# A change to a kernel

A Trainium2 kernel in Tile. Each change is traced through the code before it is run; then its result is given, and at the end why.

## The inputs

From the reference program:

~~~python
D_MODEL = 1024
BATCH = 1
SEQ = 256
DEPTH = 1
MOBA_HEAD_DIM = 64
MOBA_HEADS = (D_MODEL // 2) // MOBA_HEAD_DIM
MOBA_WIDTH = MOBA_HEADS * MOBA_HEAD_DIM
MOBA_BLOCK = 256
MOBA_TOPK = 3
Q_BLOCK = 128
GLA_HEADS = 4
GLA_VAL_DIM = (D_MODEL // 2) // GLA_HEADS
GLA_KEY_DIM = GLA_VAL_DIM // 2
GLA_VWIDTH = GLA_HEADS * GLA_VAL_DIM
GLA_KWIDTH = GLA_HEADS * GLA_KEY_DIM
GLA_GATE_RANK = 16
GLA_GATE_TAU = 16.0
GLA_CHUNK = 64
MIX_WIDTH = MOBA_WIDTH + GLA_VWIDTH
IN_COLS = 3 * MOBA_WIDTH + 2 * GLA_KWIDTH + 2 * GLA_VWIDTH + GLA_GATE_RANK
D_FF = 256 * ((8 * D_MODEL // 3 + 255) // 256)
CONV_WIDTH = 3
ROPE_THETA = 10000.0
EPS = 1e-6
kernel_name = "hymba_moba_gla_convglu"
_drawn_inputs = setup_inputs
def setup_inputs(seed: int = 0) -> dict:
    key = jax.random.key(seed)
    ks = jax.random.split(key, 16)
    f32 = jnp.float32
    D, L = D_MODEL, DEPTH
    nrm = lambda k, shape, fan: jax.random.normal(k, shape, f32) * (fan ** -0.5)
    return {
        "x": jax.random.normal(ks[0], (BATCH, SEQ, D), f32),
        "attn_norm_g": 1.0 + 0.02 * jax.random.normal(ks[1], (L, D), f32),
        "w_in": nrm(ks[2], (L, D, IN_COLS), D),
        "w_gate_up": nrm(ks[3], (L, GLA_GATE_RANK, GLA_KWIDTH), GLA_GATE_RANK),
        "b_gate": 0.1 * jax.random.normal(ks[4], (L, GLA_KWIDTH), f32),
        "gla_norm_g": 1.0 + 0.02 * jax.random.normal(ks[5], (L, GLA_HEADS, GLA_VAL_DIM), f32),
        "w_out": nrm(ks[6], (L, MIX_WIDTH, D), MIX_WIDTH),
        "ffn_norm_g": 1.0 + 0.02 * jax.random.normal(ks[7], (L, D), f32),
        "w_ffn_up": nrm(ks[8], (L, D, 2 * D_FF), D),
        "conv_w": nrm(ks[9], (L, CONV_WIDTH, 2 * D_FF), CONV_WIDTH),
        "conv_b": 0.02 * jax.random.normal(ks[10], (L, 2 * D_FF), f32),
        "w_ffn_down": nrm(ks[11], (L, D_FF, D), D_FF),
        "final_norm_g": 1.0 + 0.02 * jax.random.normal(ks[12], (D,), f32),
    }
def setup_inputs(seed=0):
    import zlib
    import numpy as np
    out = dict(_drawn_inputs(seed))
    spreads = {}
    factors = {'attn_norm_g': 2.83,
     'b_gate': 3.184,
     'gla_norm_g': 6.462,
     'ffn_norm_g': 4.105,
     'conv_b': 4.192,
     'final_norm_g': 2.892}
    for name, (base, spread) in spreads.items():
        noise = np.random.default_rng([zlib.crc32(name.encode()), seed]).standard_normal(out[name].shape)
        drawn = base * np.exp(spread * noise) if base else spread * noise
        out[name] = __import__('jax').numpy.asarray(drawn.astype(out[name].dtype))
    for name, factor in factors.items():
        out[name] = (out[name] * factor).astype(out[name].dtype)
    return out
~~~

## The kernel

This version passes the check below.

~~~python
from contextlib import ExitStack
import numpy as np
import concourse.bass as bass
import concourse.tile as tile
from concourse import mybir
from concourse._compat import with_exitstack
F32 = mybir.dt.float32
F32R = mybir.dt.float32r
I32 = mybir.dt.int32
AF = mybir.ActivationFunctionType
ALU = mybir.AluOpType
D = 1024
S = 256
KT = 8
HM, HD = 8, 64
HG, DK, DV = 4, 64, 128
RANK = 16
WARM = 7
TAU = 16.0
DFF = 2816
NP = DFF // 128
EPS = 1e-6
NG = 256 + RANK + 256
LEVELS = [1, 2, 4, 8, 16, 32]
P_FG, P_BG, P_CW, P_CB = 0, 8, 10, 10 + 3 * 2 * NP
NPAR = P_CB + 2 * NP
@with_exitstack
def trunk_kernel(ctx: ExitStack, tc: tile.TileContext, xT_d, wG_d, w5_d, wo_d, up_d, dn_d,
                 par_d, gla_g_d, fin_g_d, wgu_d, cos_d, sin_d, causal_d, lvl_d, ident_d, out_d):
    nc = tc.nc
    V, A, T, DMA = nc.vector, nc.scalar, nc.tensor, nc.sync
    ctx.enter_context(tc.manual_schedule(engines={mybir.EngineType.PE}))
    const = ctx.enter_context(tc.tile_pool(name="const", bufs=1))
    ring = ctx.enter_context(tc.tile_pool(name="ring", bufs=1))
    main = ctx.enter_context(tc.tile_pool(name="main", bufs=1))
    ps_acc = ctx.enter_context(tc.tile_pool(name="ps_acc", bufs=4, space=bass.MemoryType.PSUM))
    ps_att = ctx.enter_context(tc.tile_pool(name="ps_att", bufs=4, space=bass.MemoryType.PSUM))
    def acc():
        return ps_acc.tile([128, 512], F32, name="acc")
    def att():
        return ps_att.tile([128, 512], F32, name="att")
    A.preload_act_table_set("natural_log_exp_and_others")
    par = const.tile([128, NPAR], F32, name="par")
    cos = const.tile([128, S], F32, name="cos")
    sin = const.tile([128, S], F32, name="sin")
    lvl = const.tile([128, len(LEVELS), 32], F32, name="lvl")
    ident = const.tile([128, 128], F32, name="ident")
    id64 = const.tile([128, 64], F32, name="id64")
    wgu = const.tile([RANK, 256], F32, name="wgu")
    ones = const.tile([128, 128], F32R, name="ones")
    eps = const.tile([128, 1], F32, name="eps")
    one = const.tile([128, 1], F32, name="one")
    nc.gpsimd.memset(one, 1.0)
    nc.gpsimd.memset(eps, EPS)
    warm = const.tile([128, 128], F32, name="warm", tag="warm")
    V.memset(warm, 0.0)
    V.tensor_scalar(ones, warm, 1.0, None, op0=ALU.add)
    wp = att()
    zero = nc.const_aps.tensor(0.0, (128, 128), F32)
    def warming(n, w):
        for _ in range(n):
            T.matmul(wp[:, :w], zero, zero[:, :w], start=True, stop=True)
    warming(WARM, 128)
    warming(1, 64)
    RAW, SPL = 4, 3
    class Slot:
        def __init__(self, src, n, pieces=1):
            self.src, self.n, self.piece = src, n, n // pieces
        def load(self):
            self.raw = ring.tile([128, 2048], F32, name="raw", bufs=RAW)
            for a in range(0, self.n, self.piece):
                DMA.dma_start(self.raw[:, a:a + self.piece], self.src[:, a:a + self.piece])
        def alloc(self):
            self.hi = ring.tile([128, 2048], F32R, name="hi", bufs=SPL)
            self.lo = ring.tile([128, 2048], F32R, name="lo", bufs=SPL)
        def split_hi(self, a, b):
            A.activation(self.hi[:, a:b], self.raw[:, a:b], AF.Copy)
        def split_lo(self, a, b):
            V.tensor_sub(self.lo[:, a:b], self.raw[:, a:b], self.hi[:, a:b])
            if b == self.n:
                load_next()
        def split(self, a, b):
            self.split_hi(a, b)
            self.split_lo(a, b)
        def view(self, w):
            k = self.n // w
            return (self.hi[:, :self.n].rearrange("p (k w) -> p k w", k=k),
                    self.lo[:, :self.n].rearrange("p (k w) -> p k w", k=k))
    def mm3(out, sh, sl, mh, ml, first, last, **kw):
        T.matmul(out, sh, mh, start=first, stop=False, **kw)
        T.matmul(out, sh, ml, start=False, stop=False, **kw)
        T.matmul(out, sl, mh, start=False, stop=last, **kw)
    steps = [(g, k) for k in range(2) for g in range(3)] + [(g, k) for g in range(3) for k in range(2, 8)]
    steps += [(g, k) for g in range(3, 6) for k in range(8)]
    slots = []
    for n in range(4):
        slots.append(Slot(wG_d[:, 2 * n:2 * n + 2, :].rearrange("p k w -> p (k w)"), 2 * NG))
        if n == 0:
            slots += [Slot(w5_d[g, 0][:, :1024], 1024, 2 - g) for g in range(2)]
    for g in range(2):
        slots += [Slot(w5_d[g, 0][:, 1024:], 1024), Slot(w5_d[g, 1], 2048, 2 - g)]
    for g in range(2, 5):
        for h in range(2):
            slots.append(Slot(w5_d[g, h], 2048))
    where = {}
    for k in range(KT):
        where[0, k] = (0, 3, 4, 5)[k // 2], k % 2
        for g in (1, 2):
            where[g, k] = ((g, k), (4 + 2 * g, k - 2), (5 + 2 * g, k - 4))[min(k // 2, 2)]
        for g in range(3, 6):
            where[g, k] = 10 + 2 * (g - 3) + k // 4, k % 4
    for kh in range(2):
        for jg in range(2):
            slots.append(Slot(wo_d[kh, jg], 2048))
    ups = []
    for i in range(NP):
        ups.append(Slot(up_d[i], 2048))
    items = slots + ups
    nload = [0]
    def load_next():
        if nload[0] < len(items):
            items[nload[0]].load()
            nload[0] += 1
    xg = main.tile([128, KT + KT * S], F32, name="xg")
    pag = xg[:, :KT]
    xT = xg[:, KT:].rearrange("p (k t) -> p k t", k=KT)
    ah = main.tile([128, KT, S], F32R, name="ah", tag="ah")
    al = main.tile([128, KT, S], F32R, name="al", tag="al")
    xsqs = main.tile([128, KT, S], F32, name="xsqs", tag="mh")
    ml = main.tile([128, KT, S], F32R, name="ml")
    rsx = main.tile([128, 8], F32, name="rsx")
    for n in range(3):
        slots[n].raw = ring.tile([128, 2048], F32, name="raw", bufs=RAW)
    def load_w(n, a, b):
        DMA.dma_start(slots[n].raw[:, a:b], slots[n].src[:, a:b])
    def load_x(k0, k1):
        a, b = (KT + S * k0 if k0 else 0), KT + S * k1
        DMA.dma_start(xg[:, a:b], xT_d[:, a:b])
    load_x(0, 1)
    load_w(0, 0, 272)
    load_w(0, 272, NG)
    load_w(1, 0, 512)
    load_w(2, 0, 512)
    load_x(1, 2)
    load_w(0, NG, 2 * NG)
    load_w(1, 512, 1024)
    load_w(2, 512, 1024)
    nload[0] = 3
    load_x(2, 4)
    load_next()
    load_x(4, 8)
    def xsplit(k):
        A.activation(ah[:, k], xT[:, k], AF.Copy, scale=pag[:, k:k + 1])
        V.scalar_tensor_tensor(al[:, k], xT[:, k], pag[:, k:k + 1], ah[:, k],
                               op0=ALU.mult, op1=ALU.subtract)
    def rsqrt_t(r, ss, n, tmp, between=lambda: None):
        v, t = tmp
        V.tensor_scalar(v, ss, 1.0 / n, EPS, op0=ALU.mult, op1=ALU.add)
        A.activation(t, ss, AF.Ln, scale=1.0 / n, bias=eps)
        A.activation(r, t, AF.Exp, scale=-0.5)
        between()
        V.tensor_mul(t, r, r)
        V.scalar_tensor_tensor(t, t, -0.5, v, op0=ALU.mult, op1=ALU.mult)
        V.scalar_tensor_tensor(r, t, 1.5, r, op0=ALU.add, op1=ALU.mult)
    ap_ = ctx.enter_context(ExitStack())
    at = ap_.enter_context(tc.tile_pool(name="attn", bufs=1))
    gqk = at.tile([128, 2, NG], F32, name="gqk")
    gT = at.tile([128, 2, 2, S], F32, name="gT")
    gqT, gkT = gT[:, 0], gT[:, 1]
    gB = at.tile([128, 2, 2, 2, 128], F32, name="gB", tag="gr")
    gk1 = at.tile([128, 2, S], F32, name="gk1")
    q1 = at.tile([128, 256], F32, name="q1")
    dec = [at.tile([128, 512 >> i], F32, name=f"dec{i}") for i in range(7)]
    q128 = at.tile([128, 2, 64], F32, name="q128")
    k128 = at.tile([128, 2, 64], F32, name="k128")
    ATd = at.tile([128, 8, 64], F32, name="ATd")
    AT = at.tile([128, 8, 128], F32, name="ATf")
    AT01 = at.tile([128, 4, 128], F32, name="AT01")
    wgs = at.tile([128, 256], F32R, name="wgs")
    lrs = at.tile([128, 2, 8, RANK], F32R, name="lrs")
    lrT = at.tile([128, S], F32R, name="lrT")
    nc.gpsimd.memset(AT[64:128, :, 0:64], 0.0)
    nc.gpsimd.memset(wgs.bitcast(F32), 0.0)
    nc.gpsimd.memset(lrs.bitcast(F32), 0.0)
    mqT = at.tile([128, 4, S], F32, name="mqT")
    mkT = at.tile([128, 4, S], F32, name="mkT")
    mv = at.tile([128, 2, 512], F32, name="mv")
    gv = at.tile([128, 2, 512], F32, name="gv")
    glag = at.tile([128, 512], F32, name="glag")
    sm = at.tile([128, 64], F32, name="sm")
    causal = at.tile([128, 384], F32, name="causal")
    def rstd(tt):
        return rsx[:, tt:tt + 1]
    st = {}
    HALVES = (slice(0, 64), slice(64, 128))
    def xsq(n):
        A.activation(xsqs[:, 2 * n:2 * n + 2], xT[:, 2 * n:2 * n + 2], AF.Square)
    def xadd(n):
        V.tensor_add(xsqs[:, 0:2], xsqs[:, 0:2], xsqs[:, 2 * n:2 * n + 2])
    def xsum():
        s1 = at.tile([128, S], F32, name="s1")
        V.tensor_add(s1, xsqs[:, 0], xsqs[:, 1])
        st["s1"] = s1
        st["mh"] = main.tile([128, KT, S], F32R, name="mh", tag="mh")
    def xnorm(between):
        p = st["G"][0][1][:, 256:258]
        for tt in range(2):
            T.matmul(p[:, tt:tt + 1], st["s1"][:, tt * 128:(tt + 1) * 128], one,
                     start=True, stop=True)
        rsqrt_t(rsx[:, 0:2], p, D, (rsx[:, 4:6], rsx[:, 6:8]), between)
    def xrow():
        p = att()
        for tt in range(2):
            T.matmul(p[:, tt * 128:(tt + 1) * 128], rstd(tt).to_broadcast([128, 128]), ident,
                     is_transpose=True, start=True, stop=True)
        for t in (cos, sin):
            V.tensor_mul(t, t, p[:, :S])
    def g_evac(n):
        c0, c1 = ((0, 272), (272, 528))[n]
        for tt in range(2):
            A.activation(gqk[:, tt, c0:c1], st["G"][tt][n][:, :c1 - c0], AF.Copy, scale=rstd(tt))
    def g_wgs_hi():
        for i in range(2):
            A.activation(wgs[32 * i:32 * i + RANK], wgu, AF.Copy)
    def g_wgs_lo():
        for i in range(2, 4):
            V.tensor_sub(wgs[32 * i:32 * i + RANK], wgu, wgs[0:RANK])
    def g_lr_split():
        lr = gqk[:, :, None, 256:272].to_broadcast([128, 2, 2, RANK])
        l4 = lrs.rearrange("p a (n two z) r -> p a n two z r", two=2, z=2)[:, :, :, :, 0]
        V.tensor_copy(l4[:, :, :, 0], lr)
        V.tensor_sub(l4[:, :, :, 1], lr, l4[:, :, :, 0])
    def g_transpose_lr():
        p = att()
        for tt in range(2):
            T.transpose(p[:, tt * 128:(tt + 1) * 128].bitcast(F32R), lrs[:, tt].rearrange("p n r -> p (n r)"), identr)
        A.activation(lrT, p[:, :S], AF.Copy)
    def g_blocks():
        for w, o in enumerate((0, 272)):
            V.transpose(gB[:, w].rearrange("p r a f -> p a r f"),
                        gqk[:, :, o:o + 256].rearrange("p a (r f) -> p a r f", r=2))
    def g_turn():
        src = gB.rearrange("p w r a f -> p (w r a) f")
        dst = gT.rearrange("p w r (a t) -> p (w r a) t", a=2)
        for b in range(4):
            for q, c in ((DMA, 0), (nc.gpsimd, 1), (DMA, 2), (nc.gpsimd, 3)):
                q.dma_start(dst[32 * b:32 * b + 32, :, 32 * c:32 * c + 32], src[32 * c:32 * c + 32, :, 32 * b:32 * b + 32])
    def g_keep1():
        A.activation(gk1.rearrange("p a t -> p (a t)"), gkf, AF.Copy)
    def g_diag():
        dgp = at.tile([128, 2, 256], F32, name="e", bufs=2)
        V.tensor_mul(dgp, gqk[:, :, 0:256], gqk[:, :, 272:528])
        V.tensor_add(id64, ident[:, 0:64], ident[:, 64:128])
        dg = at.tile([128, 2, 2, 2], F32, name="dg")
        for tt in range(2):
            V.tensor_reduce(dg[:, :, tt, :], dgp[:, tt].rearrange("p (a h d) -> p a h d", a=2, h=2),
                            axis=mybir.AxisListType.X, op=ALU.add)
        st["dg"] = dg.rearrange("p a b c -> p (a b c)")
    def g_diag2(i0):
        for i in range(i0, i0 + 4):
            A.activation(ATd[:, i], id64, AF.Copy, scale=st["dg"][:, i:i + 1])
    def g_gate_mm():
        st["z"] = [att()[:, :S] for _ in range(2)]
        for pr in range(2):
            T.matmul(st["z"][pr], wgs[:, pr * 128:(pr + 1) * 128], lrT, start=True, stop=True)
    def g_gate():
        z = st["z"]
        e = at.tile([128, 512], F32, name="e", bufs=2)
        mn = at.tile([128, 512], F32, name="d")
        for pr in range(2):
            b = par[:, P_BG + pr:P_BG + pr + 1]
            A.activation(e[:, pr * S:(pr + 1) * S], z[pr], AF.Abs, bias=b)
            V.tensor_scalar(mn[:, pr * S:(pr + 1) * S], z[pr], b, 0.0, op0=ALU.add, op1=ALU.min)
        A.activation(e, e, AF.Exp, scale=-1.0)
        A.activation(e, e, AF.Ln, bias=1.0)
        st["mn"], st["ln"] = mn, e
    def g_decay():
        V.tensor_sub(st["mn"], st["mn"], st["ln"])
        A.activation(dec[0], st["mn"], AF.Exp, scale=1.0 / TAU)
    gqf = gqT.rearrange("p a t -> p (a t)")
    gkf = gkT.rearrange("p a t -> p (a t)")
    def two(x, b):
        return x.rearrange("p (n two b) -> p n two b", two=2, b=b)
    def lvl_u(l):
        b = LEVELS[l]
        if l == 0:
            V.tensor_mul(q1, two(gqf, 1)[:, :, 1, 0], two(dec[0], 1)[:, :, 1, 0])
            V.tensor_mul(two(gqf, 1)[:, :, 0, 0], two(gqf, 1)[:, :, 0, 0], two(dec[0], 1)[:, :, 0, 0])
            return
        c = b // 2
        dc = two(dec[l - 1], 1)
        n = 512 // b
        q = q1.rearrange("p (n c) -> p n c", c=1) if l == 1 else two(gqf, c)[:, :, 1]
        V.tensor_mul(two(gqf, c)[:, :, 1], q, dc[:, :, 0].to_broadcast([128, n, c]))
        V.tensor_mul(two(gkf, c)[:, :, 0], two(gkf, c)[:, :, 0], dc[:, :, 1].to_broadcast([128, n, c]))
        V.tensor_mul(dec[l], dc[:, :, 0, 0], dc[:, :, 1, 0])
    def lvl_u64():
        c = 32
        dc = two(dec[5], 1)
        V.tensor_mul(two(gqf, c)[:, :, 1], two(gqf, c)[:, :, 1], dc[:, :, 0].to_broadcast([128, 8, c]))
        V.tensor_mul(two(gkf, c)[:, :, 0], two(gkf, c)[:, :, 0], dc[:, :, 1].to_broadcast([128, 8, c]))
        V.tensor_mul(dec[6], dc[:, :, 0, 0], dc[:, :, 1, 0])
        d6 = dec[6].rearrange("p (a b c) -> p a b c", a=2, b=2)
        V.tensor_mul(q128, gqT[:, :, 192:256], d6[:, :, 1, 0:1].to_broadcast([128, 2, 64]))
        V.tensor_mul(k128, gkT[:, :, 0:64], d6[:, :, 0, 1:2].to_broadcast([128, 2, 64]))
    def keep(l):
        return (q1, gk1.rearrange("p a t -> p (a t)")) if l == 0 else (st["s1"], dec[0])
    def lvl_keep():
        q, k = keep(1)
        A.activation(q.rearrange("p (n b) -> p n b", b=2), two(gqf, 2)[:, :, 1], AF.Copy)
        A.activation(k, gkf, AF.Copy)
    def lvl_c(l, p, c):
        b = LEVELS[l]
        for g in range(4):
            for j in range(2):
                for h in range(2):
                    ps = slice(64 * h, 64 * h + 64)
                    a = g * 128 + 64 * j
                    if l < 2:
                        q, k = keep(l)
                        q = q[ps, a // 2:a // 2 + 32]
                    else:
                        q, k = two(gqf[ps, a:a + 64], b)[:, :, 1], gkf
                    T.matmul(p[h][64 * j:64 * j + 64, c + 32 * g:c + 32 * g + 32], k[ps, a:a + 64], q,
                             start=True, stop=True)
        st["lv", l] = (p, c)
    def lvl_d_(l):
        b = LEVELS[l]
        p, c = st["lv", l]
        n = 32 // b
        for h in range(2):
            o = ATd.rearrange("p (g h) (n two b) -> p g h n two b", h=2, two=2, b=b)[:, :, h, :, 1, :]
            m = lvl[:, l].bitcast(I32).rearrange("p (n b) -> p n b", b=b)[:, None].to_broadcast([128, 4, n, b])
            V.copy_predicated(o, m, p[h][:, c:c + 128].rearrange("p (g n b) -> p g n b", g=4, b=b))
    def lvl_first():
        p = [att() for _ in range(2)]
        for l in range(2):
            lvl_c(l, p, 128 * l)
    def lvl_join():
        A.activation(AT[64:128, :, 64:128], ATd[64:128], AF.Copy)
        A.activation(AT[0:64, :, 0:64], ATd[0:64], AF.Copy)
    def lvl_last():
        p = [att() for _ in range(2)]
        for g in range(4):
            for h in range(2):
                ps = slice(64 * h, 64 * h + 64)
                c = 64 * (g % 2)
                T.matmul(p[h][HALVES[g // 2], c:c + 64], gkf[ps, g * 128:g * 128 + 64],
                         gqf[ps, g * 128 + 64:(g + 1) * 128], start=True, stop=True)
        for pr in range(2):
            for t, q in enumerate((gqT[:, pr, 128:192], q128[:, pr])):
                for j, k in enumerate((k128[:, pr], gkT[:, pr, 64:128])):
                    for h in range(2):
                        ps = slice(64 * h, 64 * h + 64)
                        c = 128 + pr * 128 + 64 * t
                        T.matmul(p[h][64 * j:64 * j + 64, c:c + 64], k[ps], q[ps], start=True, stop=True)
        st["last"] = p
    def lvl_last_d():
        for h in range(2):
            p = st["last"][h]
            for a in range(2):
                A.activation(AT.rearrange("p (a g h) t -> p a g h t", a=2, h=2)[0:64, a, :, h, 64:128],
                             p[HALVES[a], 0:128].rearrange("p (g t) -> p g t", g=2), AF.Copy)
            A.activation(AT01.rearrange("p (a h) t -> p a h t", h=2)[:, :, h],
                         p[:, 128:384].rearrange("p (a t) -> p a t", a=2), AF.Copy)
    def gv_evac(tt):
        if tt == 0:
            V.tensor_scalar(rsx[:, 2:4], rsx[:, 0:2], DK ** -0.5, None, op0=ALU.mult)
        A.activation(gv[:, tt], st["gv"][tt], AF.Copy, scale=rsx[:, 2 + tt:3 + tt])
    def gr_evac(tt):
        if tt == 0:
            st["gr"] = at.tile([128, 2, 512], F32, name="gr", tag="gr")
        A.activation(st["gr"][:, tt], st["r"][tt], AF.Silu, scale=rstd(tt))
    def g_av(tt):
        p = att()
        for h in range(HG):
            pr, hh = divmod(h, 2)
            o = p[:, h * DV:(h + 1) * DV]
            vs = slice(h * DV, (h + 1) * DV)
            if tt == 1:
                T.matmul(o, AT01[:, pr * 2 + hh], gv[:, 0, vs], start=True, stop=False)
            i = (pr * 2 + tt) * 2 + hh
            T.matmul(o, AT[:, i], gv[:, tt, vs], start=(tt == 0), stop=True)
        st["o", tt] = p
    def g_norm(tt):
        p = st["o", tt]
        c = 16 * tt
        jk = at.tile([128, 512], F32, name="e", bufs=2)
        for h in range(HG):
            A.activation(jk[:, h * DV:(h + 1) * DV], p[:, h * DV:(h + 1) * DV], AF.Square,
                         accum_out=sm[:, c + h:c + h + 1])
        rsqrt_t(sm[:, c + 4:c + 8], sm[:, c:c + 4], DV, (sm[:, c + 8:c + 12], sm[:, c + 12:c + 16]))
        y = at.tile([128, 512], F32, name="y", tag="qs", bufs=2)
        for h in range(HG):
            hs = slice(h * DV, (h + 1) * DV)
            V.scalar_tensor_tensor(y[:, hs], p[:, hs], sm[:, c + 4 + h:c + 5 + h], glag[:, hs],
                                   op0=ALU.mult, op1=ALU.mult)
        st["y", tt] = y
    def g_tail():
        for tt in range(2):
            g_norm(tt)
        for tt in range(2):
            gr_evac(tt)
            g_gated(tt)
    def g_gated(tt):
        y = st["y", tt]
        V.tensor_mul(y, y, st["gr"][:, tt])
    def g_out():
        p = [att() for _ in range(2)]
        for tt in range(2):
            for h in range(HG):
                for r, rs in enumerate(HALVES):
                    c = 64 * (HG * tt + h)
                    T.transpose(p[r][:, c:c + 64], st["y", tt][rs, h * 128:(h + 1) * 128], ident[rs, rs])
        for r, rs in enumerate(HALVES):
            pv = p[r].rearrange("p (a h t) -> p a h t", a=2, h=HG)
            hi, lo = (x[:, 4:8].rearrange("p h (a t) -> p a h t", a=2)[:, :, :, rs] for x in (st["mh"], ml))
            A.activation(hi, pv, AF.Copy)
            V.tensor_sub(lo, pv, hi)
    def rope_a(which, n):
        qs = at.tile([128, 512], F32, name="qs", bufs=2)
        for i in range(4):
            a, b = 32 * i, 32 * (i ^ 1)
            A.activation(qs[a:a + 32], st["qk"[which]][n][b:b + 32], AF.Copy)
        st["rope", which, n] = qs.rearrange("p (a t) -> p a t", a=2)
    def rope_b(which, n):
        qs = st["rope", which, n]
        o = (mqT, mkT)[which][:, 2 * n:2 * n + 2]
        p = st["qk"[which]][n].rearrange("p (a t) -> p a t", a=2)
        V.tensor_tensor(o, p, cos[:, None, :].to_broadcast([128, 2, S]), op=ALU.mult)
        V.tensor_tensor(qs, qs, sin[:, None, :].to_broadcast([128, 2, S]), op=ALU.mult)
        V.tensor_add(o, o, qs)
    def mv_evac(tt):
        A.activation(mv[:, tt], st["v"][tt], AF.Copy, scale=rstd(tt))
    def m_scores(pr):
        p = [att() for _ in range(2)]
        lvl_c(pr + 2, p, 384)
        for j, qb, c in ((0, 3, 64), (1, 2, 128), (0, 0, 0), (1, 1, 0)):
            n = 64 * (qb + 1)
            for hh in range(2):
                ps = slice(64 * hh, 64 * hh + 64)
                T.matmul(p[hh][64 * j:64 * j + 64, c:c + n], mqT[ps, pr, 64 * qb:64 * qb + 64], mkT[ps, pr, 0:n],
                         start=True, stop=True)
        for hh in range(2):
            st["s", 2 * pr + hh] = p[hh]
    def masks():
        DMA.dma_start(causal[:, 0:128], causal_d[:, 128:256])
        nc.gpsimd.memset(causal[:, 128:320], 0.0)
        nc.gpsimd.memset(causal[64:128, 128:192], -1e30)
        for rs in HALVES:
            nc.gpsimd.tensor_copy(causal[rs, 320:384], causal[rs, rs])
    pes = [at.tile([128, 448], F32, name=f"pe{i}") for i in range(4)]
    for pe in pes:
        nc.gpsimd.memset(pe[64:128, 384:448], 0.0)
    def m_max(h):
        p, pe = st["s", h], pes[h % 4]
        mx = at.tile([128, 8], F32, name="mx", bufs=4)
        for i, (a, b, c) in enumerate(((0, 128, 0), (64, 320, 128))):
            V.tensor_tensor_reduce(pe[:, c:c + b - a], p[:, a:b], causal[:, c:c + b - a], -(HD ** -0.5), 3e38,
                                   ALU.add, ALU.min, mx[:, i:i + 1])
        st["mx", h] = mx
    def m_exp(h):
        pe, mx = pes[h % 4], st["mx", h]
        for i, (a, b) in enumerate(((0, 128), (128, 384))):
            A.activation(pe[:, a:b], pe[:, a:b], AF.Exp, bias=mx[:, i:i + 1], scale=-1.0,
                         accum_out=mx[:, 4 + i:5 + i])
        st["pe", h] = pe
    def m_div(h):
        mx, pe = st["mx", h], st["pe", h]
        V.reciprocal(mx[:, 6:8], mx[:, 4:6])
        A.activation(pe[:, 0:128], pe[:, 0:128], AF.Copy, scale=mx[:, 6:7])
        V.tensor_scalar(pe[:, 128:384], pe[:, 128:384], mx[:, 7:8], None, op0=ALU.mult)
    def m_pt(pr):
        p = [att() for _ in range(2)]
        for h in range(2):
            for c in range(3):
                for r, rs in enumerate(HALVES):
                    a = c * 128 + 64 * (r and c > 0)
                    T.transpose(p[r][:, (3 * h + c) * 64:(3 * h + c) * 64 + 64],
                                st["pe", 2 * pr + h][rs, a:a + 128], ident[rs, rs])
        pt = at.tile([128, 2, 384], F32, name="pt", bufs=4)
        for r in range(2):
            o = pt.rearrange("p h (c t) -> p h c t", c=3)
            i = p[r][:, :384].rearrange("p (h c t) -> p h c t", h=2, c=3)
            A.activation(o[:, :, 0, HALVES[r]], i[:, :, 0], AF.Copy)
            A.activation(o[:, :, 1:, HALVES[1 - r]], i[:, :, 1:], AF.Copy)
        st["pt", pr] = pt
    def m_av(n):
        p = att()
        for pr in (2 * n, 2 * n + 1):
            c = S * (pr % 2)
            for hh in range(2):
                h = 2 * pr + hh
                pt = st["pt", pr][:, hh]
                r = slice(64 * hh, 64 * hh + 64)
                vs = slice(64 * h, 64 * h + 64)
                T.matmul(p[r, c:c + S], mv[:, 0, vs], pt[:, 0:256], start=True, stop=False, skip_group_check=True)
                T.matmul(p[r, c + 128:c + 256], mv[:, 1, vs], pt[:, 256:384],
                         start=False, stop=True, skip_group_check=True)
        mh = st["mh"]
        pv = p.rearrange("p (a t) -> p a t", a=2)
        A.activation(mh[:, 2 * n:2 * n + 2], pv, AF.Copy)
        V.tensor_sub(ml[:, 2 * n:2 * n + 2], pv, mh[:, 2 * n:2 * n + 2])
    plan = {}
    def on(q, f, *a):
        plan.setdefault(q, []).append((f, a))
    def hi(n, *ps):
        for p in ps:
            if p == 0:
                slots[n].alloc()
            slots[n].split_hi(1024 * p, 1024 * p + 1024)
    def lo(n, *ps):
        for p in ps:
            slots[n].split_lo(1024 * p, 1024 * p + 1024)
    def do(*fs):
        for f, *a in fs:
            f(*a)
    for q, f in (
            (2, lambda: do((xsplit, 6), (xsplit, 7), (xsq, 3), (galloc, 6), (ghi, 6), (glo, 6), (ghi, 7), (glo, 7))),
            (4, lambda: do((xadd, 3), (xsum,), (hi, 6, 0), (lo, 6, 0), (g_wgs_hi,), (hi, 7, 0))),
            (12, lambda: do((xnorm, lambda: slots[7].split_lo(0, 512)), (lambda: slots[7].split_lo(512, 1024),), (g_evac, 0), (g_lr_split,), (g_evac, 1), (g_blocks,), (g_turn,), (hi, 7, 1), (lo, 7, 1), (g_wgs_lo,))),
            (12.5, lambda: do((DMA.dma_start, lvl, lvl_d), (masks,))),
            (13.5, lambda: do((hi, 8, 0))),
            (14.5, lambda: do((g_transpose_lr,), (xrow,), (lo, 8, 0), (g_diag,))),
            (16.5, lambda: do((g_gate_mm,), (g_gate,), (hi, 9, 0), (g_decay,), (lo, 9, 0), (hi, 9, 1), (lo, 9, 1))),
            (18, lambda: do((rope_a, 0, 0), (rope_b, 0, 0), (hi, 10, 0), (lo, 10, 0), (rope_a, 0, 1), (rope_b, 0, 1), (hi, 10, 1), (lo, 10, 1))),
            (20, lambda: do((g_keep1,), (lvl_u, 0), (hi, 11, 0), (lo, 11, 0), (lvl_u, 1), (hi, 11, 1), (lvl_keep,), (DMA.dma_start, glag, gla_g_d))),
            (24, lambda: do((lvl_u, 2), (rope_a, 1, 0), (rope_b, 1, 0), (lo, 11, 1), (rope_a, 1, 1), (rope_b, 1, 1), (hi, 12, 0), (lo, 12, 0), (g_diag2, 0), (g_diag2, 4))),
            (29, lambda: do((hi, 12, 1), (lvl_first,), (m_scores, 0), (m_max, 0), (m_exp, 0), (m_max, 1), (m_exp, 1), (lvl_d_, 0), (lvl_d_, 1), (lvl_u, 3), (m_div, 0), (m_div, 1), (lvl_d_, 2), (lo, 12, 1), (hi, 13, 0), (lo, 13, 0))),
            (33.5, lambda: do((hi, 13, 1), (m_scores, 1), (m_pt, 0), (m_max, 2), (m_exp, 2), (m_max, 3), (m_exp, 3), (lvl_u, 4), (m_div, 2), (m_div, 3), (lo, 13, 1), (lvl_d_, 3), (mv_evac, 0), (mv_evac, 1), (hi, 14, 0), (lo, 14, 0))),
            (36.5, lambda: do((hi, 14, 1), (m_scores, 2), (m_pt, 1), (m_max, 4), (m_exp, 4), (m_max, 5), (m_exp, 5), (lvl_u, 5), (m_div, 4), (m_div, 5), (lo, 14, 1), (lvl_d_, 4))),
            (37, lambda: do((hi, 15, 0), (lo, 15, 0))),
            (40, lambda: do((hi, 15, 1), (m_scores, 3), (m_pt, 2), (m_max, 6), (m_exp, 6), (m_max, 7), (m_exp, 7), (lvl_u64,), (lvl_d_, 5), (m_div, 6), (m_div, 7), (lvl_join,), (lo, 15, 1))),
            (41, lambda: do((gv_evac, 0), (gv_evac, 1), (hi, 16, 0), (lo, 16, 0))),
            (42, lambda: do((hi, 16, 1), (lo, 16, 1))),
            (45.5, lambda: do((m_pt, 3), (lvl_last,), (lvl_last_d,), (m_av, 0), (m_av, 1), (g_av, 0), (g_av, 1), (hi, 17, 0), (lo, 17, 0), (hi, 17, 1), (lo, 17, 1))),
            (48, lambda: do((g_tail,), (hi, 18, 0), (lo, 18, 0), (hi, 18, 1), (lo, 18, 1))),
            (51, lambda: do((g_out,),)),
            (52, lambda: do((A.preload_act_table_set, "abs_reciprocal_sqrt_and_small"), (hi, 19, 0), (lo, 19, 0), (hi, 19, 1), (lo, 19, 1)))):
        on(q, f)
    ctx.enter_context(tc.manual_schedule(engines={mybir.EngineType.Activation, mybir.EngineType.DVE}))
    def galloc(k):
        if k % 2 == 0:
            slots[where[0, k][0]].alloc()
    def ghi(k):
        slots[where[0, k][0]].split_hi(NG * (k % 2), NG * (k % 2) + NG)
    def glo(k):
        slots[where[0, k][0]].split_lo(NG * (k % 2), NG * (k % 2) + NG)
    slots[0].alloc()
    V.tensor_copy(slots[0].hi[:, :272], slots[0].raw[:, :272])
    xsplit(0)
    slots[0].split_hi(272, NG)
    slots[0].split_lo(0, 272)
    slots[0].split_lo(272, NG)
    slots[1].alloc()
    slots[1].split(0, 256)
    slots[1].split(256, 512)
    slots[2].alloc()
    slots[2].split(0, 512)
    xsplit(1)
    slots[0].split(NG, NG + 272)
    slots[0].split(NG + 272, 2 * NG)
    slots[1].split(512, 1024)
    xsq(0)
    slots[2].split(512, 1024)
    for dst, src in ((ident, ident_d), (cos, cos_d), (sin, sin_d), (par, par_d), (wgu, wgu_d)):
        DMA.dma_start(dst, src)
    identr = const.tile([128, 128], F32R, name="identr", tag="warm")
    nc.gpsimd.tensor_copy(identr, ident)
    for k in (2, 4):
        xsplit(k)
        xsplit(k + 1)
        if k > 2:
            xsq(k // 2)
        galloc(k)
        ghi(k)
        glo(k)
        ghi(k + 1)
        glo(k + 1)
        if k == 2:
            xsq(k // 2)
        xadd(k // 2)
    def emit(q):
        for f, a in plan.get(q, []):
            f(*a)
    names = ["G", "q", "k", "v", "gv", "r"]
    for q, (g, k) in enumerate(steps):
        emit(q)
        if k == 0:
            if g == 0:
                st["G"] = [(att(), att()) for _ in range(2)]
            else:
                st[names[g]] = [acc() for _ in range(2)]
        n, kk = where[g, k]
        h_, l_ = slots[n].view(512 if g else NG)
        if g in (1, 2):
            for pr in range(4):
                if pr == 2:
                    emit(q + 0.5)
                cs = slice(pr * 128, pr * 128 + 128)
                o = st[names[g]][pr // 2][:, (pr % 2) * S:(pr % 2 + 1) * S]
                if q < 6:
                    for i, x in enumerate((ah, al)):
                        T.matmul(o, h_[:, kk, cs], x[:, k], start=k == 0 and pr % 2 == 0 and i == 0, stop=False,
                                 skip_group_check=True)
                    continue
                mm3(o, h_[:, kk, cs], l_[:, kk, cs],
                    ah[:, k], al[:, k], k == 0 and pr % 2 == 0, k == KT - 1, skip_group_check=True)
            if q < 6:
                for pr in range(4):
                    T.matmul(st[names[g]][pr // 2][:, (pr % 2) * S:(pr % 2 + 1) * S],
                             l_[:, kk, pr * 128:pr * 128 + 128], ah[:, k], start=False, stop=False,
                             skip_group_check=True)
            continue
        if g == 0:
            for i, (mov, sta) in enumerate(((h_, ah), (h_, al), (l_, ah))):
                if i == 1:
                    emit(q + 0.5)
                for c, (c0, c1) in enumerate(((0, 272), (272, 528))):
                    for tt in range(2):
                        T.matmul(st["G"][tt][c][:, :c1 - c0], sta[:, k, tt * 128:(tt + 1) * 128],
                                 mov[:, kk, c0:c1], start=k == 0 and i == 0, stop=k == KT - 1 and i == 2)
            continue
        for tt in range(2):
            if tt:
                emit(q + 0.5)
            sh = ah[:, k, tt * 128:(tt + 1) * 128]
            sl = al[:, k, tt * 128:(tt + 1) * 128]
            mm3(st[names[g]][tt], sh, sl, h_[:, kk], l_[:, kk], k == 0, k == KT - 1)
    hh_ = main.tile([128, KT, S], F32R, name="hh", tag="ah")
    hl_ = main.tile([128, KT, S], F32R, name="hl", tag="al")
    wacc = [acc() for _ in range(4)]
    def hsum(n):
        V.tensor_add(sqs[:, 0:2], sqs[:, 0:2], sqs[:, n:n + 2])
    for q in range(48, 64):
        ph, j = divmod(q - 48, 8)
        emit(q)
        if q == 56:
            ctx.enter_context(tc.manual_schedule())
        o = wacc[j % 4][:, (j // 4) * S:(j // 4 + 1) * S]
        h_, l_ = slots[16 + 2 * ph + j // 4].view(512)
        cs = slice((j % 4) * 128, (j % 4 + 1) * 128)
        for kk in range(4):
            if kk == 2:
                emit(q + 0.5)
            k = 4 * ph + kk
            mm3(o, h_[:, kk, cs], l_[:, kk, cs], st["mh"][:, k], ml[:, k],
                ph == 0 and kk == 0 and j < 4, ph == 1 and kk == 3, skip_group_check=True)
        if ph == 1:
            if j == 0:
                ap_.close()
                ff = ctx.enter_context(tc.tile_pool(name="ffn", bufs=1, reuse_waits="tile"))
                sqs = ff.tile([128, KT, S], F32, name="sqs", tag="big")
            if j % 4 == 0:
                ups[j // 4].alloc()
            hT = xT
            piece = (j % 4 * 512, j % 4 * 512 + 512) if j < 6 else None
            if piece:
                ups[j // 4].split_hi(*piece)
            V.tensor_add(hT[:, j], o, xT[:, j])
            A.activation(hh_[:, j], hT[:, j], AF.Copy, scale=par[:, P_FG + j:P_FG + j + 1])
            if piece:
                ups[j // 4].split_lo(*piece)
            V.scalar_tensor_tensor(hl_[:, j], hT[:, j], par[:, P_FG + j:P_FG + j + 1], hh_[:, j],
                                   op0=ALU.mult, op1=ALU.subtract)
            if j in (4, 6):
                hsum(j - 2)
            A.activation(sqs[:, j], hT[:, j], AF.Square)
    downs = {}
    def dload(i):
        d = ff.tile([128, D], F32, name="draw", bufs=3)
        DMA.dma_start(d, dn_d[i])
        downs[i] = [d]
    def dhi(i):
        hi = ff.tile([128, D], F32R, name="dhi", bufs=4)
        lo = ff.tile([128, D], F32R, name="dlo", bufs=4)
        A.activation(hi, downs[i][0], AF.Copy)
        downs[i] += [hi, lo]
    def dlo(i):
        d, hi, lo = downs[i]
        V.tensor_sub(lo, d, hi)
    finb = ff.tile([128, D], F32, name="finb")
    rb = ff.tile([128, S], F32, name="rb")
    us = [ff.tile([128, 2, S + 2], F32, name=f"us{i}") for i in range(3)]
    for u in us:
        nc.gpsimd.memset(u[:, :, 0:2], 0.0)
    def ffn_stat():
        p = acc()[:, :S]
        T.matmul(p, ones, s1h, start=True, stop=False)
        T.matmul(p, ones, s1l, start=False, stop=True)
        r, t = sqs[:, 3], sqs[:, 4]
        A.activation(r, p, AF.Abs_reciprocal_sqrt, scale=1.0 / D, bias=eps)
        A.activation(t, r, AF.Square)
        A.preload_act_table_set("silu_and_others")
        V.scalar_tensor_tensor(t, p, D * EPS, t, op0=ALU.add, op1=ALU.mult)
        V.tensor_scalar(t, t, -0.5 / D, 1.5, op0=ALU.mult, op1=ALU.add)
        V.tensor_mul(rb, t, r)
    upo, cv, gg = {}, {}, {}
    SPLIT_BANKS = (0, NP - 1)
    def up_alloc(i):
        if i in SPLIT_BANKS:
            upo[i] = [att()[:, :S], att()[:, :S]]
        else:
            p = att()
            upo[i] = [p[:, :S], p[:, S:], p]
    def up_mm(i, half, ks):
        h_, l_ = ups[i].view(256)
        cs = slice(half * 128, half * 128 + 128)
        for k in ks:
            mm3(upo[i][half], h_[:, k, cs], l_[:, k, cs], hh_[:, k], hl_[:, k], k == 0, k == KT - 1)
    def conv_u(i, a):
        u = us[i % 3]
        if a is None:
            V.tensor_tensor(u[:, :, 2:], upo[i][2].rearrange("p (a t) -> p a t", a=2),
                            rb[:, None, :].to_broadcast([128, 2, S]), op=ALU.mult)
        else:
            V.tensor_mul(u[:, a, 2:], upo[i][a], rb)
    def conv_a(i, a):
        u = us[i % 3]
        if i not in cv:
            cv[i] = ff.tile([128, 2, S], F32, name="c", bufs=3)
        m = a * NP + i
        A.activation(cv[i][:, a], u[:, a, 2:], AF.Identity, bias=par[:, P_CB + m:P_CB + m + 1],
                     scale=par[:, P_CW + 2 * 2 * NP + m:P_CW + 2 * 2 * NP + m + 1])
    def conv_b(i, a):
        c, u = cv[i], us[i % 3]
        m = a * NP + i
        for w in (1, 0):
            wc = P_CW + w * 2 * NP + m
            V.scalar_tensor_tensor(c[:, a], u[:, a, w:w + S], par[:, wc:wc + 1], c[:, a],
                                   op0=ALU.mult, op1=ALU.add)
        if a == 0:
            A.activation(c[:, 0], c[:, 0], AF.Silu)
    def gate_hi(i):
        c = cv[i]
        V.tensor_mul(c[:, 0], c[:, 0], c[:, 1])
        gh = ff.tile([128, S], F32R, name="gh", bufs=4)
        gl = ff.tile([128, S], F32R, name="gl", bufs=4)
        A.activation(gh, c[:, 0], AF.Copy)
        gg[i] = (gh, gl)
    def gate_lo(i):
        gh, gl = gg[i]
        V.tensor_sub(gl, cv[i][:, 0], gh)
    EDGES = ((0, 512, 1024), (0, 384, 768, 1024))
    BANKS = (2, 3)
    dacc = {}
    def part(x, tt, n):
        return x[:, EDGES[tt][n]:EDGES[tt][n + 1]]
    def down_mm(i, tt, n):
        gh, gl = gg[i]
        _, hi, lo = downs[i]
        ts = slice(tt * 128, (tt + 1) * 128)
        if i == 0:
            dacc[tt, n] = (acc() if n < 2 else att())[:, :EDGES[tt][n + 1] - EDGES[tt][n]]
        mm3(dacc[tt, n], gh[:, ts], gl[:, ts], part(hi, tt, n), part(lo, tt, n), i == 0, i == NP - 1,
            skip_group_check=True)
    hN = xg[:, KT:].rearrange("p (a d) -> p a d", a=2)
    def blocks(n):
        if n == 0:
            st["hB"] = ff.tile([128, 2, KT, 128], F32, name="hB", tag="big")
        V.transpose(st["hB"][:, :, 2 * n:2 * n + 2].rearrange("p a k t -> p k a t"),
                    hT[:, 2 * n:2 * n + 2].rearrange("p k (a t) -> p k a t", a=2))
    def to_rows(b):
        src = st["hB"].rearrange("p a k t -> p (a k) t")
        dst = hN.rearrange("p a (k b f) -> p (a k) b f", k=KT, b=4)
        for c in range(4):
            DMA.dma_start(dst[32 * c:32 * c + 32, :, b], src[32 * b:32 * b + 32, :, 32 * c:32 * c + 32])
    def residual(tt, n):
        V.tensor_add(dacc[tt, n], dacc[tt, n], part(hN[:, tt], tt, n))
    DOWN = [(tt, n) for tt in range(2) for n in range(BANKS[tt])]
    def hi(n, p):
        if p == 0:
            ups[n].alloc()
        ups[n].split_hi(1024 * p, 1024 * p + 1024)
    def lo(n, p):
        ups[n].split_lo(1024 * p, 1024 * p + 1024)
    def conv_bb(i):
        conv_b(i, 0)
        conv_b(i, 1)
    def ids(i):
        conv_a(i, 0)
        conv_a(i, 1)
    up_alloc(0)
    for ks in (range(KT - 1), (KT - 1,)):
        for half in range(2):
            up_mm(0, half, ks)
    dload(0)
    ups[1].split_hi(1024, 2048)
    hi(2, 0)
    hsum(6)
    s1 = ff.tile([128, S], F32, name="s1")
    V.tensor_add(s1, sqs[:, 0], sqs[:, 1])
    s1h, s1l = (ff.tile([128, S], F32R, name=n, bufs=4) for n in ("gh", "gl"))
    V.tensor_copy(s1h, s1)
    V.tensor_sub(s1l, s1, s1h)
    ups[1].split_lo(1024, 2048)
    hi(2, 1)
    lo(2, 0)
    lo(2, 1)
    dload(1)
    DMA.dma_start(finb, fin_g_d)
    up_alloc(1)
    up_mm(1, 0, range(KT))
    hi(3, 0)
    lo(3, 0)
    hi(3, 1)
    lo(3, 1)
    ffn_stat()
    up_mm(1, 1, range(KT))
    conv_u(0, 0)
    conv_u(0, 1)
    ids(0)
    dload(2)
    up_alloc(2)
    up_mm(2, 0, range(KT))
    hi(4, 0)
    lo(4, 0)
    hi(4, 1)
    up_mm(2, 1, range(KT))
    conv_u(1, None)
    lo(4, 1)
    conv_bb(0)
    dhi(0)
    ids(1)
    gate_hi(0)
    dlo(0)
    gate_lo(0)
    dload(3)
    up_alloc(3)
    up_mm(3, 0, range(KT))
    up_mm(3, 1, range(KT))
    hi(5, 0)
    conv_bb(1)
    conv_u(2, None)
    ids(2)
    lo(5, 0)
    hi(5, 1)
    gate_hi(1)
    dhi(1)
    conv_bb(2)
    gate_lo(1)
    gate_hi(2)
    dhi(2)
    lo(5, 1)
    gate_lo(2)
    dlo(1)
    dlo(2)
    for i in range(4, NP):
        if i < NP - 1:
            dload(i)
        nxt = i + 2 < NP
        up_alloc(i)
        for half in ((0, 1) if i < NP - 1 else (1, 0)):
            up_mm(i, half, range(KT))
        if nxt:
            hi(i + 2, 0)
        conv_u(i - 1, None)
        ids(i - 1)
        if nxt:
            lo(i + 2, 0)
            hi(i + 2, 1)
        conv_bb(i - 1)
        if 8 <= i < 12:
            blocks(i - 8)
        if 12 <= i < 16:
            to_rows(i - 12)
        if 16 <= i < 21:
            residual(*DOWN[i - 16])
        if i < NP - 1:
            for n in ((0, 1) if i == 4 else (i - 3,)):
                for d in DOWN:
                    down_mm(n, *d)
        dhi(i - 1 if i < NP - 1 else i)
        gate_hi(i - 1)
        if nxt:
            lo(i + 2, 1)
        if i == NP - 1:
            conv_u(i, 1)
            conv_a(i, 1)
        gate_lo(i - 1)
        if i < NP - 1:
            dlo(i - 1)
        if i == NP - 2:
            dload(NP - 1)
            dhi(i)
            dlo(i)
    n = NP - 1
    conv_b(n, 1)
    dlo(n)
    conv_u(n, 0)
    conv_a(n, 0)
    conv_b(n, 0)
    gate_hi(n)
    gate_lo(n)
    A.preload_act_table_set("abs_reciprocal_sqrt_and_small")
    for i in range(NP - 4, NP - 1):
        down_mm(i, 0, 0)
        down_mm(i, 0, 1)
    down_mm(NP - 4, 1, 0)
    down_mm(n, 0, 0)
    down_mm(n, 0, 1)
    for i in range(NP - 3, NP):
        down_mm(i, 1, 0)
    for p in (1, 2):
        for i in range(NP - 4, NP):
            down_mm(i, 1, p)
    fin = ff.tile([128, 24], F32, name="fin")
    yy = ff.tile([128, 2, D], F32, name="yy", tag="big")
    for tt in range(2):
        y = yy[:, tt]
        c = 12 * tt
        last = BANKS[tt] - 1
        vn, r, t = (fin[:, c + n:c + n + 1] for n in range(3))
        for n in range(BANKS[tt]):
            d = dacc[tt, n]
            ss, v = (fin[:, c + m + 2 * n:c + m + 2 * n + 1] for m in (5, 6))
            jk = ff.tile([128, 512], F32, name="jk")
            A.activation(jk[:, :d.shape[-1]], d, AF.Square, scale=D ** -0.5, accum_out=ss)
            if n == 0:
                V.tensor_scalar(v, ss, EPS, None, op0=ALU.add)
            elif n < last:
                V.tensor_add(v, ss, vb)
            if n < last:
                vb = v
                V.tensor_mul(part(y, tt, n), dacc[tt, n], part(finb, tt, n))
        A.activation(r, ss, AF.Abs_reciprocal_sqrt, bias=vb)
        V.tensor_scalar(vn, ss, vb, -0.5, op0=ALU.add, op1=ALU.mult)
        V.scalar_tensor_tensor(t, r, vn, r, op0=ALU.mult, op1=ALU.mult)
        V.scalar_tensor_tensor(r, t, 1.5, r, op0=ALU.add, op1=ALU.mult)
        rows = out_d[tt * 128:(tt + 1) * 128]
        if tt:
            a = EDGES[1][2]
            V.tensor_scalar(y[:, 512:a], y[:, 512:a], r, None, op0=ALU.mult)
            DMA.dma_start(rows[:, 512:a], y[:, 512:a])
            A.activation(y[:, :256], y[:, :256], AF.Copy, scale=r)
            DMA.dma_start(rows[:, :256], y[:, :256])
            V.scalar_tensor_tensor(y[:, a:], d, r, finb[:, a:], op0=ALU.mult, op1=ALU.mult)
            DMA.dma_start(rows[:, a:], y[:, a:])
            A.activation(y[:, 256:512], y[:, 256:512], AF.Copy, scale=r)
            A.dma_start(rows[:, 256:512], y[:, 256:512])
        else:
            V.scalar_tensor_tensor(part(y, tt, n), dacc[tt, n], r, part(finb, tt, n), op0=ALU.mult, op1=ALU.mult)
            A.activation(part(y, tt, 0), part(y, tt, 0), AF.Copy, scale=r)
            DMA.dma_start(rows, y)
def _layout(inputs):
    a = {k: np.asarray(v) for k, v in inputs.items()}
    x = a["x"][0]
    w = a["w_in"][0]
    f = np.ascontiguousarray
    def ktile(m):
        return m.reshape(-1, 128, m.shape[1]).transpose(1, 0, 2)
    xT = f(np.concatenate([a["attn_norm_g"][0].reshape(8, 128).T,
                           ktile(x.T).reshape(128, KT * S)], axis=1))
    wG = f(ktile(np.concatenate([w[:, 1536:1792], w[:, 3072:3088], w[:, 1792:2048]], axis=1)))
    w5 = np.stack([w[:, c:c + 512].reshape(2, 4, 128, 512).transpose(0, 2, 1, 3).reshape(2, 128, 2048)
                   for c in (0, 512, 1024, 2048, 2560)])
    wo = a["w_out"][0].reshape(2, 4, 128, 2, 512).transpose(0, 3, 2, 1, 4).reshape(2, 2, 128, 2048)
    up = a["w_ffn_up"][0].reshape(8, 128, 2, NP, 128).transpose(3, 1, 0, 2, 4).reshape(NP, 128, 2048)
    dn = a["w_ffn_down"][0].reshape(NP, 128, D)
    cols = [a["ffn_norm_g"][0].reshape(8, 128),
            a["b_gate"][0].reshape(2, 128)]
    cols += [a["conv_w"][0, j].reshape(2 * NP, 128) for j in range(3)]
    cols += [a["conv_b"][0].reshape(2 * NP, 128)]
    par = f(np.concatenate(cols, axis=0).T)
    gla_g = f(np.broadcast_to(a["gla_norm_g"][0].reshape(1, 512), (128, 512)))
    fin_g = f(np.broadcast_to(a["final_norm_g"].reshape(1, D), (128, D)))
    inv = (1.0 / (np.float32(10000.0) ** (np.arange(0, HD, 2, dtype=np.float32) / np.float32(HD)))).astype(np.float32)
    ang = np.arange(S, dtype=np.float32)[:, None] * inv[None, :]
    c32, s32 = np.cos(ang.astype(np.float64)), np.sin(ang.astype(np.float64))
    cos = np.concatenate([c32, c32] * 2, axis=1).T.astype(np.float32)
    sin = np.concatenate([-s32, s32] * 2, axis=1).T.astype(np.float32)
    i = np.arange(128)
    causal = np.where(i[:, None] >= i[None, :], 0.0, -1e30).astype(np.float32)
    causal = np.concatenate([np.zeros_like(causal), causal], axis=1)
    lvl = np.zeros((128, len(LEVELS), 32), np.float32)
    j = np.arange(32)
    for n, b in enumerate(LEVELS):
        lvl[:, n] = (i[:, None] % 64 // b) == (2 * (j // b))[None, :]
    return {"xT": xT, "wG": wG, "w5": f(w5), "wo": f(wo), "up": f(up), "dn": f(dn),
            "par": par, "gla_g": gla_g, "fin_g": fin_g, "wgu": f(a["w_gate_up"][0]),
            "cos": f(cos), "sin": f(sin), "causal": causal, "lvl": lvl,
            "ident": np.eye(128, dtype=np.float32)}
def kernel(**inputs):
    import concourse.bacc as _bacc
    from concourse.bass_utils import run_bass_kernel_spmd as _run
    nc = _bacc.Bacc("TRN2", target_bir_lowering=False, num_devices=1)
    arrays, args = {}, []
    for name, a in _layout(inputs).items():
        arrays[f"in_{name}"] = a
        args.append(nc.dram_tensor(f"in_{name}", a.shape, mybir.dt.from_np(a.dtype),
                                   kind="ExternalInput").ap())
    args.append(nc.dram_tensor("out_y", (S, D), F32, kind="ExternalOutput").ap())
    with tile.TileContext(nc) as tc:
        trunk_kernel(tc, *args)
    r = _run(nc, [arrays], core_ids=[0])
    return r.results[0]["out_y"].reshape(1, S, D)
~~~

## The check

Each version is built for the chip and then run in the instruction-level simulator with its race detector on. The run must end, and the outputs must be finite and agree with the reference within bounds. A version can fail by a data race, a semaphore race, a deadlock, NaN or inf, wrong values, a read of memory that it has not written, or a refusal by the build. The simulator fills memory that was never written with NaN and refuses most reads of bytes that still belong to an earlier tile. Tile gives a tile its slot at its first write; tiles of one tag take their slots in the order in which the code first writes them, while other ready work may be reordered; a deadlock over slots is found when the kernel is built. The race detector takes semaphore waits and drains, with what follows from them, as order. Queue order serves between TensorE's matmuls and transposes, except in the row-tile case below; on another engine it does not order a compute instruction's write after an earlier compute instruction's read, whatever the distance. It also counts as data races, when nothing orders them, two engines on one PSUM bank and 32-partition quadrant, reads included; two matmuls from different row tiles of one tiling mode into one bank and quadrant; and two Pool instructions in which different Q7 cores both read or both write the same 16 partitions, the cores being counted from each operand's start partition. A wait on an engine's compute instruction covers its earlier compute instructions. Most reads of SBUF or PSUM bytes last written under another tensor's name are refused, padding included.

## Change 1, to the kernel above

~~~diff
--- before.py
+++ after.py
@@ -239,14 +239,14 @@
         for w, o in enumerate((0, 272)):
             V.transpose(gB[:, w].rearrange("p r a f -> p a r f"),
                         gqk[:, :, o:o + 256].rearrange("p a (r f) -> p a r f", r=2))
-    def g_turn():
+    def g_turn(q, n0, n1):
         src = gB.rearrange("p w r a f -> p (w r a) f")
         dst = gT.rearrange("p w r (a t) -> p (w r a) t", a=2)
-        for b in range(4):
-            for q, c in ((DMA, 0), (nc.gpsimd, 1), (DMA, 2), (nc.gpsimd, 3)):
-                q.dma_start(dst[32 * b:32 * b + 32, :, 32 * c:32 * c + 32], src[32 * c:32 * c + 32, :, 32 * b:32 * b + 32])
+        for n in range(n0, n1):
+            b, c = divmod(n, 4)
+            q.dma_start(dst[32 * b:32 * b + 32, :, 32 * c:32 * c + 32], src[32 * c:32 * c + 32, :, 32 * b:32 * b + 32])
     def g_keep1():
-        A.activation(gk1.rearrange("p a t -> p (a t)"), gkf, AF.Copy)
+        nc.gpsimd.tensor_copy(gk1.rearrange("p a t -> p (a t)"), gkf)
     def g_diag():
         dgp = at.tile([128, 2, 256], F32, name="e", bufs=2)
         V.tensor_mul(dgp, gqk[:, :, 0:256], gqk[:, :, 272:528])
@@ -518,13 +518,13 @@
     for q, f in (
             (2, lambda: do((xsplit, 6), (xsplit, 7), (xsq, 3), (galloc, 6), (ghi, 6), (glo, 6), (ghi, 7), (glo, 7))),
             (4, lambda: do((xadd, 3), (xsum,), (hi, 6, 0), (lo, 6, 0), (g_wgs_hi,), (hi, 7, 0))),
-            (12, lambda: do((xnorm, lambda: slots[7].split_lo(0, 512)), (lambda: slots[7].split_lo(512, 1024),), (g_evac, 0), (g_lr_split,), (g_evac, 1), (g_blocks,), (g_turn,), (hi, 7, 1), (lo, 7, 1), (g_wgs_lo,))),
-            (12.5, lambda: do((DMA.dma_start, lvl, lvl_d), (masks,))),
+            (12, lambda: do((xnorm, lambda: slots[7].split_lo(0, 512)), (lambda: slots[7].split_lo(512, 1024),), (g_evac, 0), (g_lr_split,), (g_evac, 1), (g_blocks,), (g_turn, nc.gpsimd, 0, 10), (hi, 7, 1), (lo, 7, 1), (g_turn, DMA, 10, 16), (g_keep1,), (g_wgs_lo,))),
             (13.5, lambda: do((hi, 8, 0))),
-            (14.5, lambda: do((g_transpose_lr,), (xrow,), (lo, 8, 0), (g_diag,))),
-            (16.5, lambda: do((g_gate_mm,), (g_gate,), (hi, 9, 0), (g_decay,), (lo, 9, 0), (hi, 9, 1), (lo, 9, 1))),
-            (18, lambda: do((rope_a, 0, 0), (rope_b, 0, 0), (hi, 10, 0), (lo, 10, 0), (rope_a, 0, 1), (rope_b, 0, 1), (hi, 10, 1), (lo, 10, 1))),
-            (20, lambda: do((g_keep1,), (lvl_u, 0), (hi, 11, 0), (lo, 11, 0), (lvl_u, 1), (hi, 11, 1), (lvl_keep,), (DMA.dma_start, glag, gla_g_d))),
+            (14.5, lambda: do((g_transpose_lr,), (xrow,), (lo, 8, 0))),
+            (16, lambda: do((g_gate_mm,), (g_gate,), (hi, 9, 0), (g_decay,), (lo, 9, 0), (hi, 9, 1))),
+            (17, lambda: do((DMA.dma_start, lvl, lvl_d), (masks,))),
+            (18, lambda: do((lo, 9, 1), (lvl_u, 0), (lvl_u, 1), (rope_a, 0, 0), (rope_b, 0, 0), (hi, 10, 0), (lo, 10, 0), (rope_a, 0, 1), (rope_b, 0, 1), (hi, 10, 1), (lo, 10, 1))),
+            (20, lambda: do((hi, 11, 0), (lo, 11, 0), (g_diag,), (hi, 11, 1), (lvl_keep,), (DMA.dma_start, glag, gla_g_d))),
             (24, lambda: do((lvl_u, 2), (rope_a, 1, 0), (rope_b, 1, 0), (lo, 11, 1), (rope_a, 1, 1), (rope_b, 1, 1), (hi, 12, 0), (lo, 12, 0), (g_diag2, 0), (g_diag2, 4))),
             (29, lambda: do((hi, 12, 1), (lvl_first,), (m_scores, 0), (m_max, 0), (m_exp, 0), (m_max, 1), (m_exp, 1), (lvl_d_, 0), (lvl_d_, 1), (lvl_u, 3), (m_div, 0), (m_div, 1), (lvl_d_, 2), (lo, 12, 1), (hi, 13, 0), (lo, 13, 0))),
             (33.5, lambda: do((hi, 13, 1), (m_scores, 1), (m_pt, 0), (m_max, 2), (m_exp, 2), (m_max, 3), (m_exp, 3), (lvl_u, 4), (m_div, 2), (m_div, 3), (lo, 13, 1), (lvl_d_, 3), (mv_evac, 0), (mv_evac, 1), (hi, 14, 0), (lo, 14, 0))),
~~~

### Trace

1. The diff, hunk by hunk.
   - `g_turn` now takes a queue and a range and uses `b, c = divmod(n, 4)`. It touches `gB` (tag "gr") and `gT`.
   - `g_keep1` moves from ScalarE to `nc.gpsimd.tensor_copy`. It reads `gkf` and writes `gk1`.
   - Entry 12: blocks 0–9 go on Pool, then `(hi, 7, 1)` and `(lo, 7, 1)`, blocks 10–15 on sync, `g_keep1`, `g_wgs_lo`.
   - Entry 12.5, the `lvl` load and `masks`, moves to 17.
   - `g_diag` moves from 14.5 to 20. It touches tag "e", `id64` and `dg`.
   - The gate group moves from 16.5 to 16, and `(lo, 9, 1)` from there to 18.
   - `lvl_u` 0 and 1 move from 20 to the front of 18. `lvl_keep` stays at 20.

2. Are the new plan keys reached? `steps` has 6 entries with k below 2, then g=0 at q=6–11, g=1 at 12–17, g=2 at 18–23, g=3 at 24–31. Keys 16, 17, 18 and 20 are integers, which `emit(q)` meets at the loop top. `do` unpacks `(g_turn, nc.gpsimd, 0, 10)` as f plus three arguments. All are emitted.

3. Does `g_turn` still cover `gT`? n=0 gives (b,c)=(0,0), n=9 gives (2,1), n=10 gives (2,2), n=15 gives (3,3). That is sixteen distinct blocks, each a 32-partition by 8 by 32 copy, and no destination is named twice. The pairing of `dst[32b..., 32c...]` with `src[32c..., 32b...]` is kept. Each DMA has 32·8 = 256 runs of 128 bytes, and Pool issues ten instead of eight. Two more such transfers are small growth for the ring: 16 partitions of 16 KiB hold 16384 descriptors of 16 bytes per side, against about 2560. `gB` is written by `g_blocks` before any of them, and its slot partner `gr` is first written at 48.

4. Is `gpsimd.tensor_copy` legal on these operands? `gk1` and `gkf` are fp32 in SBUF, 128 partitions, 512 elements each; neither is PSUM, which GPSIMD cannot reach. A same-dtype copy leaves the values alone.

5. Does `g_keep1` get the keys before decay? It must follow all 16 DMAs and precede `lvl_u(1)`, which writes `two(gkf, c)[:, :, 0]`. It is traced at 12 after both `g_turn` calls; `lvl_u(1)` is traced at 18. `lvl_u(0)` writes only `q1` and `gqf`. Tile records the read-after-write on the DMAs and the write-after-read for VectorE across engines, so semaphores hold both. The DMAs come from two queues; the Trainium skill's page on DMA bandwidth and descriptors says completion is known only by each DMA's full semaphore count, and these are tracked per instruction. The reader, `lvl_c(0, ...)`, comes at 29 and uses `gk1` and `q1`.

6. Could Pool and the sync queue wait on each other? `g_keep1` waits on sync blocks 10–15. On sync, traced ahead of them, is item 11's load from `(lo, 7, 1)`. That waits for the raw slot of item 7, freed by VectorE's `split_lo`, which needs ScalarE's `split_hi` and item 7's own earlier load. None of these needs Pool work behind `g_keep1`: the next Pool work is `masks`, whose first reader is `m_max` at 29. `identr`, needed at 14.5, is traced well before. No cycle forms.

7. Q7 cores: does `g_keep1` clash with a 64-partition Pool instruction? It uses cores 4–7 on partitions 64–127, while `masks` has a memset and a copy starting at 64, whose cores count from there (0–3). If `g_keep1` goes first, the second causal memset overlaps the first one's bytes and waits on it, covering earlier Pool work. If Pool is reordered and `masks` goes first, no shared bytes exist between the copy's `causal` and `gkf`/`gk1`. The passing start has `memset(AT[64:128...])` beside the full-height memset of `wgs`, likewise with disjoint bytes. Those lines show such neighbours present, though not whether waits are placed between them, so a small doubt stays on this access.

8. The gate at 16. `g_gate_mm` reads `lrT`, written by ScalarE at 14.5, and `wgs`, whose low rows `g_wgs_lo` fills at 12. The "att" tiles before it are the two of 14.5; with two for z, all four slots are filled. The G tiles end with `g_evac` at 12. `xrow`'s tile is freed by the cos/sin multiplies, and `lvl_first` asks only at 29.

9. Ring slots. `hi`/`lo` have 3 buffers, so slot 9 takes slot 6's. Slot 6 serves g=1, k=2,3 at q=12,13, all issued before 16. Slot 10 takes slot 7's, used at q=14–17; its alloc is at 18, after them. Does the late `(lo, 9, 1)` starve PE? Slot 9 columns 1024–2047 are kk=2,3, i.e. k=6,7 at q=22,23; the write is traced at 18. Its `load_next` follows slot 8's call at 14.5, so item 13 is loaded fifth in the same order. `hi(13, 0)` at 29 finds `raw` set.

10. Tag "e", 2 buffers. First writes are now gate `e` (16), `dgp` (20), then `jk` twice at 48. `e` ends with `g_decay`; `dgp` ends with the reduce at 20. Both are 2 KiB per partition. `g_diag` reads `gqk`, which nothing rewrites after `g_evac`, so the later place gives the same products. `id64` and `dg` are then written at 20 and read by `g_diag2` at 24.

11. The levels at 18. `lvl_u(0)` needs `dec[0]` from `g_decay` at 16. The even half of `gqf` is scaled, and the odd goes to `q1`. `lvl_u(1)` then reads `q1`, `dec[0]` and `gkf` and writes `dec[1]`. `lvl_keep` at 20 overwrites `s1` and `dec[0]` on ScalarE after `lvl_u(1)`'s reads, with a cross-engine wait. `lvl_u(2)` follows at 24, so the level-1 snapshot is right. The ropes behind it on VectorE free acc slots for v at 24; `lvl_u` waits on DMAs, ScalarE work and the Pool copy already issued, never on v.

12. The late loads. `lvl` is read first by `lvl_d_(0)` at 29, and `causal`, outside `masks` itself, by `m_max` at 29. Both are written at 17, under the same names, and tracked dependencies cover a slow DMA.

13. Weighing. No certain fault appears. The riskiest new access is the Pool read of `gkf` beside DMAs from two queues and the later VectorE write; the tracked dependencies on `g_keep1`, traced between `g_turn` and `lvl_u(1)`, close it. The remaining risk is a Pool core-pair race if the scheduler puts `masks` before the copy, then a slot cycle. The forecast is that the version passes.

Verdict before the run: it passes the check (chance of passing: 87 in 100).

### Result

The version passed the check. It also gave the right result on a Trainium2 chip.

## Why change 1 passed

A near version read memory that it had not written, or went out of bounds:

~~~text
RuntimeError: Attempt to read data for sbuf tensor gT_123 (id: 28) accessed memory that's partially uninitialized
~~~

From that version to this one:

~~~diff
--- before.py
+++ after.py
@@ -519,5 +519,5 @@
             (2, lambda: do((xsplit, 6), (xsplit, 7), (xsq, 3), (galloc, 6), (ghi, 6), (glo, 6), (ghi, 7), (glo, 7))),
             (4, lambda: do((xadd, 3), (xsum,), (hi, 6, 0), (lo, 6, 0), (g_wgs_hi,), (hi, 7, 0))),
-            (12, lambda: do((xnorm, lambda: slots[7].split_lo(0, 512)), (lambda: slots[7].split_lo(512, 1024),), (g_evac, 0), (g_lr_split,), (g_evac, 1), (g_blocks,), (g_turn, nc.gpsimd, 0, 10), (g_keep1,), (hi, 7, 1), (lo, 7, 1), (g_turn, DMA, 10, 16), (g_wgs_lo,))),
+            (12, lambda: do((xnorm, lambda: slots[7].split_lo(0, 512)), (lambda: slots[7].split_lo(512, 1024),), (g_evac, 0), (g_lr_split,), (g_evac, 1), (g_blocks,), (g_turn, nc.gpsimd, 0, 10), (hi, 7, 1), (lo, 7, 1), (g_turn, DMA, 10, 16), (g_keep1,), (g_wgs_lo,))),
             (13.5, lambda: do((hi, 8, 0))),
             (14.5, lambda: do((g_transpose_lr,), (xrow,), (lo, 8, 0))),
~~~

The easiest break is `g_keep1`, moved from entry 20 to 12. It reads all of `gkf`, half of `gT`, which only the sixteen DMAs of `g_turn` fill, and those are now traced in two calls. In this version `(g_keep1,)` stands after `(g_turn, DMA, 10, 16)`, so blocks 10 to 15 exist as earlier writers, and Tile makes the Pool copy wait for both queues' DMAs.

The near version traced it after `(g_turn, nc.gpsimd, 0, 10)` only. With `b, c = divmod(n, 4)`, the blocks missing then were b=2 with c=2,3 and all of b=3, that is, partitions 64–95 for half of the columns and 96–127 entirely. A tracked dependency reaches back only to writes already traced, so nothing held the copy for them. The message names `gT_123` as "partially uninitialized", which fits this read. The message gives the rule on unwritten bytes, and the missing writers follow from the code.

On the other side the copy must precede `lvl_u(1)`, which scales `gkf` in place. That is traced at 18, so the VectorE write waits for the Pool read. The first reader of `gk1` is `lvl_first` at 29.

The trace in hindsight. The forecast was right. Step 5 decided it: `g_keep1` traced "at 12 after both `g_turn` calls" and before `lvl_u(1)`. Step 3 supplied the full count of sixteen blocks.

Step 9 is false in "item 13 is loaded fifth": each finished `split_lo` loads the item four further on, so slot 9's is the tenth such call and loads item 13, the fourteenth item. The order is still unchanged.

Step 7 left the Pool core pairs partly open, and did not take up the `pe[64:128, 384:448]` memsets, which also start at 64. The clean run settles that doubt for the built schedule in the checker. The build and run also settle the doubt about a slot cycle.

To carry over. When a bulk transfer is split into several calls and a reader is moved beside them, count which blocks each call writes and check that the reader is traced after the last one and before the first in-place update of those bytes.
